# A change to a kernel

A Trainium2 kernel in raw Bass. Each change is traced through the code before it is run; then its result is given, and at the end why.

## The inputs

From the reference program:

~~~python
D_MODEL = 1024
BATCH = 1
SEQ = 512
DEPTH = 2
DEC_BATCH = 8
DEC_SEQ = 1
PAST_LEN = 4096
PAGE_SIZE = 128
N_META = 16
N_MIXERS = 2
N_RET_LAYERS = (DEPTH + 1) // 2
N_CONV_LAYERS = DEPTH // 2
RET_HEADS = 4
RET_DK = D_MODEL // RET_HEADS
RET_DV = 2 * RET_DK
RET_VDIM = RET_HEADS * RET_DV
RET_IN = 2 * D_MODEL + 2 * RET_VDIM
RET_CHUNK = 128
ROPE_BASE = 10000.0
CONV_DIM = D_MODEL
CONV_WIDTH = 3
D_FF = 2816
FFN_CONV_WIDTH = 3
NORM_EPS = 1e-6
GN_EPS = 1e-6
kernel_name = "retnet_shortconv_convffn_decoder_step"
_drawn_inputs = setup_inputs
def setup_inputs(seed: int = 0) -> dict:
    key = jax.random.key(seed)
    ks = jax.random.split(key, 20)
    nrm = jax.random.normal
    f32 = jnp.float32
    return {
        "x_prompt": nrm(ks[0], (BATCH, SEQ, D_MODEL), f32),
        "x_sample": nrm(ks[1], (DEC_BATCH, DEC_SEQ, D_MODEL), f32),
        "state_ret": 0.05 * nrm(ks[2], (N_RET_LAYERS, DEC_BATCH, RET_HEADS, RET_DK, RET_DV), f32),
        "state_conv": nrm(ks[3], (N_CONV_LAYERS, DEC_BATCH, CONV_WIDTH - 1, CONV_DIM), f32),
        "state_ffn": nrm(ks[4], (DEPTH, DEC_BATCH, FFN_CONV_WIDTH - 1, D_FF), f32),
        "meta_tokens": nrm(ks[5], (N_META, D_MODEL), f32),
        "norm_mix": 1.0 + 0.05 * nrm(ks[6], (DEPTH, D_MODEL), f32),
        "norm_ffn": 1.0 + 0.05 * nrm(ks[7], (DEPTH, D_MODEL), f32),
        "norm_final": 1.0 + 0.05 * nrm(ks[8], (D_MODEL,), f32),
        "w_ret_in": nrm(ks[9], (N_RET_LAYERS, D_MODEL, RET_IN), f32) * D_MODEL ** -0.5,
        "w_ret_out": nrm(ks[10], (N_RET_LAYERS, RET_VDIM, D_MODEL), f32) * RET_VDIM ** -0.5,
        "w_sc_in": nrm(ks[11], (N_CONV_LAYERS, D_MODEL, 3 * CONV_DIM), f32) * D_MODEL ** -0.5,
        "w_sc_conv": nrm(ks[12], (N_CONV_LAYERS, CONV_WIDTH, CONV_DIM), f32) * CONV_WIDTH ** -0.5,
        "w_sc_out": nrm(ks[13], (N_CONV_LAYERS, CONV_DIM, D_MODEL), f32) * CONV_DIM ** -0.5,
        "w_ffn_in": nrm(ks[14], (DEPTH, D_MODEL, 2 * D_FF), f32) * D_MODEL ** -0.5,
        "w_ffn_conv": nrm(ks[15], (DEPTH, FFN_CONV_WIDTH, D_FF), f32) * FFN_CONV_WIDTH ** -0.5,
        "b_ffn_conv": 0.02 * nrm(ks[16], (DEPTH, D_FF), f32),
        "w_ffn_out": nrm(ks[17], (DEPTH, D_FF, D_MODEL), f32) * D_FF ** -0.5,
    }
def setup_inputs(seed=0):
    import zlib
    import numpy as np
    out = dict(_drawn_inputs(seed))
    spreads = {}
    factors = {'b_ffn_conv': 3.849}
    for name, (base, spread) in spreads.items():
        noise = np.random.default_rng([zlib.crc32(name.encode()), seed]).standard_normal(out[name].shape)
        drawn = base * np.exp(spread * noise) if base else spread * noise
        out[name] = __import__('jax').numpy.asarray(drawn.astype(out[name].dtype))
    for name, factor in factors.items():
        out[name] = (out[name] * factor).astype(out[name].dtype)
    return out
~~~

## The kernel

This version passes the check below. Parts that the changes do not touch are left out, as marked.

~~~python
from contextlib import ExitStack
import numpy as np
import concourse.bass as bass
from concourse import mybir
F32 = mybir.dt.float32
F32R = mybir.dt.float32r
ACT = mybir.ActivationFunctionType
ALU = mybir.AluOpType
P = 128
D = 1024
KD = D // P
N_META, SEQ, NB = 16, 512, 8
TP = N_META + SEQ
T = TP + NB
HEADS, DK, DV = 4, 256, 512
VDIM = HEADS * DV
DFF = 2816
JF = DFF // P
PAST = 4096
EPS = 1e-6
BLK = [(128 * j, min(128, TP - 128 * j)) for j in range(5)]
PCOL = [0, 528, 928, 1200, 1344]
PTOT = 1368
TILE = 32
C_RET = 8
N_RET = T - C_RET
N_SC = T - 12
UNIT = 1024
NR, NS = 2, 4
U_HEAD = 16
U_FFN_IN = [HEADS * U_HEAD, HEADS * U_HEAD + 44 + 22 + 24 + 8]
U_FFN_OUT = [u + 44 for u in U_FFN_IN]
U_SC_IN = U_FFN_OUT[0] + 22
U_SC_OUT = U_SC_IN + 24
U_ALL = U_FFN_OUT[1] + 22
X_SETUP = 0
PAIR_A, PAIR_B = (1, 2), (0, 3)
PAIRS = (PAIR_A, PAIR_B)
INNER = (1, 2, 3, 1)
DOWN = PAIR_A + PAIR_B
XW_RET = X_SETUP + 8 * HEADS
XW_FFN = [XW_RET + 8, XW_RET + 24]
XW_SC = XW_RET + 16
N_CONST = 7
K_LAG = 2
Z_AT = (2, 4, 7, 8)
SEED = 3
FF_CONV, FF_BIAS, FF_ROWS = 32, 38, 40
D_MIX, D_FFN, D_FINAL, D_CONV, D_STATE, D_ROWS = 0, 2, 4, 5, 8, 24
def build(nc, io):
    ctx = ExitStack()
    def sem(name):
        return ctx.enter_context(nc.semaphore(name))
    def sb(name, shape, dt=F32, scope=ctx):
        return scope.enter_context(nc.sbuf_tensor(name, shape, dt))
    with ctx:
        X = sb("x_res", [P, KD, T])
        with ExitStack() as s0:
            YT = sb("y_t", [P, KD, 520], scope=s0)
        HH = sb("h_hi", [P, KD * T + P], F32R)
        HL = sb("h_lo", [P, KD * T + P], F32R)
        RAW = sb("w_raw", [P, NR, UNIT])
        WH = sb("w_hi", [P, NS, UNIT], F32R)
        WL = sb("w_lo", [P, NS, UNIT], F32R)
        TMP = sb("tmp", [P, 5, T])
        R = sb("rms", [P, T])
        RN = sb("rms_rows", [P, 5])
        CF = sb("ffn_consts", [P, JF, FF_ROWS])
        CD = sb("model_consts", [P, KD, D_ROWS])
        GF = [sb(f"ffn_last{l}", [P, 10, JF]) for l in range(2)]
        GC = sb("conv_last", [P, 10, KD])
        IDENT = sb("ident", [P, P])
        MEAN_D = sb("mean_d", [P, P])
        MEAN_V = sb("mean_v", [P, P])
        EPST = sb("eps", [P, 1])
        SEEDT = sb("seed", [P, 8])
        SEL = sb("row_sum", [P, NB])
        PS = ctx.enter_context(nc.psum_tensor("ps", [P, 8, 512], F32))
        VSCR = nc.dram_tensor("v_scratch", (NB, DV), F32, kind="Internal").ap()
        with ExitStack() as s1:
            SQ = sb("x_squares", [P, KD, T], scope=s1)
        with ExitStack() as s2:
            with ExitStack() as s3:
                VB = sb("v_bcast", [P, NB, DV], scope=s3)
            ZRH = sb("ret_z_hi", [P, 4, N_RET], F32R, scope=s2)
            ZRL = sb("ret_z_lo", [P, 4, N_RET], F32R, scope=s2)
            S = sb("state_ring", [P, 4, 2 * DV], scope=s2)
            KV = sb("kv_out", [P, 2, DV], scope=s2)
            Q = sb("q_rot", [P, 2, T], scope=s2)
            K = sb("k_rot", [P, 2, T], scope=s2)
            V = sb("v_rows", [P, 5, DV], scope=s2)
            KN = sb("k_rows", [P, 5, DK], scope=s2)
            G = sb("gate", [P, 4 * N_RET], scope=s2)
            PR = sb("scores", [P, PTOT], scope=s2)
            O = sb("ret_out", [P, 4, T], scope=s2)
            OS = sb("dec_out_rows", [P, DV], scope=s2)
            QG = sb("dec_q", [P, 2, NB], scope=s2)
            QM = sb("dec_q_spread", [P, 2, 96], scope=s2)
            KD8 = sb("dec_k", [P, 2, NB], scope=s2)
            DEC = sb("decay", [P, TP + 6 + 24], scope=s2)
            COS = sb("cos_r", [P, T], scope=s2)
            SIN = sb("sin_r", [P, T], scope=s2)
        with ExitStack() as s4:
            ZH = sb("z_hi", [P, JF, N_SC], F32R, scope=s4)
            ZL = sb("z_lo", [P, JF, N_SC], F32R, scope=s4)
        with ExitStack() as s5:
            YN = sb("y_rows", [P, 5, D], scope=s5)
# ... lines 108 to 110 left out
        dec_in = sem("dec_in")
        s_in = [sem(f"s_in{r}") for r in range(4)]
        s_out = [sem(f"s_out{r}") for r in range(4)]
        v_sent, kv_sent, copied, sent = (
            sem("v_sent"), sem("kv_sent"), sem("copied"), sem("sent"))
        vb_in = [sem(f"vb_in{half}") for half in range(2)]
        head_stored, rows_seen = sem("head_stored"), sem("rows_seen")
# ... lines 118 to 130 left out
        v_ready, kn_ready, kv_ready = sem("v_ready"), sem("kn_ready"), sem("kv_ready")
        samp_kv, o_ready, os_ready = sem("samp_kv"), sem("o_ready"), sem("os_ready")
        o_sq, g_std, g_silu, z_hi = sem("o_sq"), sem("g_std"), sem("g_silu"), sem("ret_z_hi_ready")
        conv_some, ff_silu, ff_hi = sem("conv_some"), sem("ff_silu"), sem("ff_hi")
# ... lines 135 to 137 left out
        h_lo, ss_sum, r_ready, rn_ready = sem("h_lo_ready"), sem("ss_sum"), sem("r_ready"), sem("rn_ready")
        rope, qm_ready, p_ready, s_upd = sem("rope"), sem("qm_ready"), sem("p_ready"), sem("s_upd")
        ot_read, o_sum, o_cent, o_sum2 = sem("ot_read"), sem("o_sum"), sem("o_cent"), sem("o_sum2")
        g_rs, g_lin, z_mul, z_lo = sem("g_rs"), sem("g_lin"), sem("z_mul"), sem("ret_z_lo_ready")
# ... lines 142 to 147 left out
        def spans(w):
            w0 = w + (-w) % 4
            at = 0 if w0 == w else 512 - w0
            return ((0, at, w0), (1, 0, 2 * w - w0))
        def halves(ap, a=2):
            if a == 2 and spans(ap.shape[-1] // 2)[0][1]:
                return ap
            return ap.rearrange("p (a n) -> p a n", a=a)
        def slot(s, w):
            at = spans(w)[0][1]
            if at:
                return PS[:].rearrange("p b n -> p (b n)")[:, 1024 * s + at:1024 * s + at + 2 * w]
            return PS[:, 2 * s:2 * s + 2, 0:w]
        def h_cols(t, k, c, n):
            return t[:, k * T + c:k * T + c + n]
        w_all = io["w_units"]
        block = ctx.enter_context(nc.Block())
        @block.gpsimd
        def _(pool):
            pool.memset(IDENT[:], 0.0).then_inc(const_ready, 1)
            pool.memset(MEAN_D[:], 1.0 / D).then_inc(const_ready, 1)
            pool.memset(MEAN_V[:], 1.0 / DV).then_inc(const_ready, 1)
            pool.memset(EPST[:], EPS).then_inc(const_ready, 1)
            pool.memset(HH[:, KD * T:].bitcast(F32), 0.0).then_inc(const_ready, 1)
            pool.memset(HL[:, KD * T:].bitcast(F32), 0.0).then_inc(const_ready, 1)
            pool.wait_ge(const_ready, 1)
            pool.affine_select(out=IDENT[:], in_=IDENT[:], compare_op=ALU.not_equal, fill=1.0, base=0,
                               pattern=[[-1, P]], channel_multiplier=1).then_inc(const_ready, 1)
            pool.memset(SEEDT[:, 0:1], 0.0).then_inc(unit_done, NS)
            pool.memset(SEEDT[:, 1:2], 0.0).then_inc(hi_ready, NR)
            pool.memset(SEEDT[:, 2:3], 0.0).then_inc(lo_ready, NR)
            pool.memset(SEEDT[:, 3:4], 0.0).then_inc(up_read, SEED)
            pool.memset(SEEDT[:, 4:5], 0.0).then_inc(sc_read, SEED)
            pool.memset(QM[:], 0.0).then_inc(const_ready, 1)
        @block.sync
        def _(sp):
            def load(c, m=0, i=0):
                need = m * i + (c + 1)
                sp.wait_ge(hi_ready, need)
                sp.wait_ge(lo_ready, need)
                if c == U_SC_IN + 4:
                    sp.sem_inc(head_stored, 1)
                src = w_all[bass.ds(m * i + c, 1)].rearrange("o p n -> (o p) n")
                sp.dma_start(RAW[:, c % NR, :], src).then_inc(raw_in[c % NR], 16)
            def in_heads(h, n):
                load(n, U_HEAD, h)
            def x_tile(k):
                sp.dma_start(X[:, k, :], io["x_all"][:, k, :]).then_inc(x_in[k], 16)
            st_in = io["state_ret"][0].rearrange("b h (i e) v -> b h i (e v)", e=2)
            st_out = io["ret_s"][0].rearrange("b h (i e) v -> b h i (e v)", e=2)
            kv_dst = io["ret_p"][0, 0].rearrange("h (i e) v -> h i (e v)", e=2)
            sp.dma_start(RAW[:, 0, 0:512], w_all[0, :, 0:512]).then_inc(half_in, 16)
            x_tile(0)
            sp.dma_start(CD[:], io["model_consts"]).then_inc(const_in, 16)
            sp.dma_start(RAW[:, 0, 512:], w_all[0, :, 512:]).then_inc(raw_in[0], 16)
            x_tile(1)
            in_heads(0, 1)
            x_tile(2)
            x_tile(3)
            in_heads(0, 2)
            x_tile(4)
            in_heads(0, 3)
            for k in range(5, KD):
                x_tile(k)
            sp.dma_start(COS[:], io["cos"]).then_inc(tab_in, 16)
            sp.dma_start(SIN[:], io["sin"]).then_inc(tab_in, 16)
            sp.dma_start(CF[:], io["ffn_consts"]).then_inc(ffn_in, 16)
            def head(h, first):
                for n in range(4 if first else 0, 6):
                    in_heads(h, n)
                if first:
                    sp.wait_ge(ss_sum, 7)
                sp.dma_start(DEC[:], io["decay"][bass.ds(h, 1)].rearrange("o p n -> (o p) n")).then_inc(dec_in, 16)
                for b in range(4):
                    sp.dma_start(S[:, b, :], st_in[b, bass.ds(h, 1)].rearrange("o p n -> (o p) n")).then_inc(s_in[b], 16)
                for n in range(6, 14):
                    in_heads(h, n)
                sp.wait_ge(v_ready, 3 * h + 1)
                sp.dma_start(VSCR, V[16:24, 4, :]).then_inc(v_sent, 16)
                sp.wait_ge(v_sent, 16 * h + 16)
                for half in range(2):
                    b = half * NB // 2
                    sp.dma_start(VB[:, b:b + NB // 2, :], VSCR[b:b + NB // 2, :].partition_broadcast(P)).then_inc(vb_in[half], 16)
                def store(b):
                    sp.wait_ge(s_upd, 8 * h + (b + 1))
                    sp.dma_start(st_out[b, bass.ds(h, 1)].rearrange("o p n -> (o p) n"), S[:, b % 4, :]).then_inc(s_out[b % 4], 16)
                def reload(f):
                    sp.wait_ge(s_out[f], 32 * h + 16)
                    sp.dma_start(S[:, f, :], st_in[f + 4, bass.ds(h, 1)].rearrange("o p n -> (o p) n")).then_inc(s_in[f], 16)
                for b in range(4):
                    store(b)
                    if b > 0:
                        reload(b - 1)
                reload(3)
                sp.wait_ge(kv_ready, h + 1)
                sp.dma_start(kv_dst[bass.ds(h, 1)].rearrange("o p n -> (o p) n"),
                             KV[:].rearrange("p e v -> p (e v)")).then_inc(kv_sent, 16)
                for b in range(4, NB):
                    store(b)
                sp.wait_ge(kv_sent, 16 * h + 16)
                sp.sem_inc(head_stored, 1)
                for r in range(4):
                    sp.wait_ge(s_out[r], 32 * h + 32)
                sp.sem_inc(head_stored, 1)
                for n in range(14, 16):
                    in_heads(h, n)
            head(0, True)
            with sp.Fori(1, HEADS) as h:
                head(h, False)
            for l in range(2):
                sp.dma_start(io["ffn_s0"][l], io["state_ffn"][l, :, 1, :]).then_inc(copied, 16)
            sp.dma_start(io["conv_s0"], io["state_conv"][0, :, 1, :]).then_inc(copied, 16)
            def ffn_units(l):
                with sp.Fori(0, JF // 2) as i:
                    for n in range(4):
                        load(U_FFN_IN[l] + n, 4, i)
                for n in range(22):
                    load(U_FFN_OUT[l] + n)
                    if n == 4:
                        sp.wait_ge(gf_kept, JF * (l + 1))
                        sp.dma_start(io["ffn_last"][l], GF[l][:].rearrange("p t j -> p (t j)")).then_inc(sent, 16)
            ffn_units(0)
            with sp.Fori(0, 4) as i:
# ... lines 271 to 274 left out
            sp.wait_ge(gc_kept, KD)
            sp.dma_start(io["conv_last"], GC[:].rearrange("p t j -> p (t j)")).then_inc(sent, 16)
            ffn_units(1)
            for b in range(4):
                sp.wait_ge(y_out, b + 1)
                sp.wait_ge(end_act, b + 1)
                sp.dma_start(io["y_prompt"][0, P * b:P * (b + 1), :], YN[:, b, :]).then_inc(sent, 16)
            sp.wait_ge(y_out, 6)
            sp.dma_start(io["y_sample"][:, 0, :], YN[0:NB, 4, :]).then_inc(sent, 16)
            sp.wait_ge(copied, 48)
            sp.wait_ge(sent, 16 * (5 + 2 + 1))
        @block.tensor
        def _(pe):
            mm = pe.matmul
            def three(s, w, lhs, xh, xl, first, last):
                wh, wl = lhs
                for n, (a, b) in enumerate(((wh, xh), (wh, xl), (wl, xh))):
                    lo = 0
                    for half, at, n_col in spans(w):
                        out = mm(PS[:, 2 * s + half, at:at + n_col], a, b[:, lo:lo + n_col],
                                 start=first and n == 0, stop=last and n == 2)
                        lo += n_col
                return out
            def unit_ready(c, m=0, i=0):
                pe.wait_ge(lo_ready, m * i + (NR + c + 1))
            def lhs_pair(c, kk, e):
                lo = kk * 256 + e * P
                return WH[:, c % NS, lo:lo + P], WL[:, c % NS, lo:lo + P]
# ... lines 303 to 315 left out
            def statistic(s, ones, src, w):
                lo = 0
                for half, at, n_col in spans(w):
                    out = mm(PS[:, 2 * s + half, at:at + n_col], ones[:], src[:, lo:lo + n_col], start=True, stop=True)
                    lo += n_col
                return out
            def norm_statistic(norm, x_all, n):
                pe.wait_ge(ss_sum, 7 * (norm + 1))
                pe.wait_ge(x_written, x_all)
                statistic(3, MEAN_D, TMP[:, 2, 0:n], n // 2).then_inc(stat_done, 1)
            def first_qk():
                pe.wait_ge(const_ready, N_CONST)
                def part(c, slot_no, k, e):
                    return three(slot_no, T // 2, lhs_pair(c, k % 4, e), h_cols(HH, k, 0, T), h_cols(HL, k, 0, T),
                                 k == 0, k == KD - 1)
# ... lines 331 to 355 left out
                out.then_inc(unit_done, 1)
                pe.wait_ge(ss_sum, 7)
                pe.wait_ge(rope, 4)
                statistic(1, MEAN_D, TMP[:, 2, :], T // 2).then_inc(stat_done, 1)
# ... lines 360 to 362 left out
                out.then_inc(rows_stat, 1)
            def head(h, first, last):
                if first:
                    first_qk()
# ... lines 367 to 399 left out
                for j, (m0, mn) in enumerate(BLK):
                    if j == 0:
                        pe.wait_ge(v_some, 2 * h + 1)
                        pe.wait_ge(v_ready, 3 * h + 2)
                    if j == 1:
                        pe.wait_ge(v_some, 2 * h + 2)
                        pe.wait_ge(v_ready, 3 * h + 3)
                    for e in range(2):
                        if j == 0:
# ... lines 409 to 425 left out
                def samples(b0):
                    for c in range(4):
                        pe.wait_ge(s_in[c], 32 * h + 4 * b0 + 16)
                    for e in range(2):
                        for c in range(4):
                            at = (b0 + c) * NB
                            out = mm(PS[TILE * c:TILE * c + TILE, 1, :], QM[:, e, at:at + TILE], S[:, c, e * DV:(e + 1) * DV],
                                     start=b0 == 0 and e == 0, stop=b0 == 4 and e == 1)
                    out.then_inc(samp_done, 4)
# ... lines 435 to 437 left out
                for dt in range(4):
                    if dt == 2:
                        pe.wait_ge(kv_ready, h + 1)
                    if dt == 3:
                        pe.wait_ge(o_ready, 4 * h + 1)
# ... lines 443 to 454 left out
                def gate_part(u, slots, kk, e):
                    k = 4 * (u % 2) + kk
                    return three(slots[e], N_RET // 2, lhs_pair(u, kk, e), h_cols(HH, k, C_RET, N_RET),
                                 h_cols(HL, k, C_RET, N_RET), k == 0, k == KD - 1)
# ... lines 459 to 520 left out
            def ffn(l, norm):
                c0, n_in = (8, 528) if l == 0 else (12, 524)
                w, wo = n_in // 2, (n_in - 4) // 2
                u0 = U_FFN_IN[l]
                x_all = XW_RET if l == 0 else XW_SC
                def body(i, first):
                    if first:
                        pe.wait_ge(x_written, x_all - 2)
                        pair_of_k(c0, PAIR_A, u0, w, h_ready=8 * norm, between=lambda: norm_statistic(norm, x_all, n_in))
                        pe.wait_ge(rstd, norm + 1)
                    else:
                        pe.wait_ge(up_read, 2 * i + (JF * l + SEED))
                        pair_of_k(c0, PAIR_A, u0, w, 4, i)
                        pe.wait_ge(gate_read, 2 * i + JF * l)
                    pair_of_k(c0, PAIR_B, u0 + 2, w, 4, i)
                body(0, True)
                with pe.Fori(1, JF // 2) as i:
                    body(i, False)
                for n in range(22):
                    g, v = divmod(n, 11)
                    c = U_FFN_OUT[l] + n
                    unit_ready(c)
                    order = [(kk, t) for kk in range(2) for t in range(4)]
                    if v == 10:
                        order = [(kk, t) for t in range(4) for kk in range(2)]
                    for kk, t in order:
                        j = 2 * v + kk
                        if g == 0 and t == 0:
                            pe.wait_ge(ff_lo, JF * l + 8 * l + j + 1)
                        if j == 0:
                            if g == 1:
                                pe.wait_ge(x_written, XW_FFN[l] - 8 + t + 1)
                            elif t == 0:
                                pe.wait_ge(up_read, JF * (l + 1) + SEED)
                            elif t >= 2:
                                pe.wait_ge(gate_read, JF * (l + 1) + t - 3)
                        at = kk * 512 + t * P
                        out = three(DOWN[t], wo, (WH[:, c % NS, at:at + P], WL[:, c % NS, at:at + P]),
                                    ZH[:, j, 0:2 * wo], ZL[:, j, 0:2 * wo], j == 0, j == JF - 1)
                        if v == 10 and kk == 1 and t < 3:
                            out.then_inc(down_done, 1)
                    out.then_inc(unit_done, 1)
# ... lines 563 to 598 left out
            ffn(1, 3)
            def y_rows(bank, b, half):
                n = P if b < 4 else NB
                for k in range(4 * half, 4 * half + 4):
                    if b == 0:
                        pe.wait_ge(y_ready, k + 1)
                    out = pe.transpose(PS[0:n, bank, (k % 4) * P:(k % 4 + 1) * P], YT[:, k, b * P:b * P + n], IDENT[:])
                out.then_inc(y_t, 1)
# ... lines 607 to 610 left out
            for b in range(3):
                y_rows((0, 1, 6)[b], b, 1)
            pe.wait_ge(ss_sum, 35)
            for b in range(5):
                n = P if b < 4 else NB
# ... lines 616 to 623 left out
        def _(act):
            fn = act.activation
            def split_hi(c, m=0, i=0):
                act.wait_ge(unit_done, m * i + (c + 1))
                rounds = c // NR + 1
                act.wait_ge(raw_in[c % NR], (16 * m // NR) * i + 16 * rounds)
                fn(WH[:, c % NS, :], RAW[:, c % NR, :], ACT.Copy).then_inc(hi_ready, 1)
            def norm_tile(k, norm, c, n, g):
                if g is not None:
                    fn(h_cols(HH, k, c, n), X[:, k, c:c + n], ACT.Copy, scale=CD[:, k, g:g + 1]).then_inc(h_hi, 1)
                else:
                    fn(YT[:, k, :], X[:, k, c:c + n], ACT.Copy, scale=CD[:, k, D_FINAL:D_FINAL + 1]).then_inc(y_ready, 1)
                if k >= 2:
                    act.wait_ge(ss_sum, 7 * norm + k - 1)
                fn(TMP[:, k % 2, 0:n], X[:, k, c:c + n], ACT.Square).then_inc(h_sq, 1)
            def root(s, w, dst, done):
                fn(dst, slot(s, w), ACT.Sqrt, bias=EPST[:]).then_inc(done, 1)
# ... lines 641 to 645 left out
            def square_x(k):
                fn(SQ[:, k, :], X[:, k, :], ACT.Square).then_inc(h_sq, 1)
            for k in range(KD):
# ... lines 649 to 654 left out
                if k in (1, 3, 4):
                    split_hi((1, 2, 3)[k // 2 if k < 4 else 2])
                if k > 0:
                    square_x(k - 1)
# ... lines 659 to 668 left out
            def head(h, first, last):
                for n in range(3 if first else 0, 5):
                    split_hi(n + NS, U_HEAD, h)
                for n in range(5, 7):
# ... lines 673 to 675 left out
                for b in (4, 0, 3):
                    n = P if b < 4 else 24
                    fn(V[0:n, b, :], PS[0:n, (2, 3, 4, 5, 0)[b], :], ACT.Copy, scale=RN[0:n, b:b + 1]).then_inc(v_ready, 1)
                split_hi(7 + NS, U_HEAD, h)
                act.wait_ge(dec_in, 16 * h + 16)
                act.wait_ge(knat_done, 2 * h + 1)
                for j, (m0, mn) in enumerate(BLK):
                    if j == 4:
                        act.wait_ge(knat_done, 2 * h + 2)
                    src = PS[0:mn, (6, 6, 7, 7, 1)[j], (j % 2) * DK:(j % 2 + 1) * DK]
                    fn(KN[0:mn, j, :], src, ACT.Copy, scale=DEC[0:mn, TP + j:TP + j + 1]).then_inc(kn_ready, 1)
                def outer(b):
                    if b in (0, NB // 2):
                        act.wait_ge(vb_in[b // (NB // 2)], 16 * h + 16)
                    if b >= 2:
                        act.wait_ge(s_upd, 8 * h + (b - 1))
                    for e in range(2):
                        at = (b % 2) * 1024 + e * DV
                        fn(G[:, at:at + DV], VB[:, b, :], ACT.Copy, scale=KD8[:, e, b:b + 1]).then_inc(samp_kv, 1)
                outer(0)
                outer(1)
                act.wait_ge(kv_done, h + 1)
                fn(KV[:], PS[:, 6:8, :], ACT.Copy).then_inc(kv_ready, 1)
                outer(2)
                outer(3)
                for dt in range(4):
                    act.wait_ge(inner_done, 4 * h + (dt + 1))
                    fn(halves(O[:, dt, :]), slot(INNER[dt], 268), ACT.Copy).then_inc(o_ready, 1)
                    if dt < 2:
                        outer(dt + 4)
                act.wait_ge(samp_done, 8 * h + 8)
                fn(OS[:], PS[:, 1, :], ACT.Copy).then_inc(os_ready, 1)
                outer(6)
                outer(7)
                split_hi(8 + NS, U_HEAD, h)
                for dt in range(4):
                    act.wait_ge(o_cent, 4 * h + (dt + 1))
                    fn(TMP[:, dt, 0:N_RET], O[:, dt, C_RET:], ACT.Square).then_inc(o_sq, 1)
                split_hi(9 + NS, U_HEAD, h)
                act.wait_ge(gstat_done, 2 * h + 2)
                root(3, N_RET // 2, halves(TMP[:, 4, 0:N_RET]), g_std)
                def silu(t):
                    act.wait_ge(g_lin, 4 * h + (t + 1))
                    g = G[:, t * N_RET:(t + 1) * N_RET]
                    fn(g, g, ACT.Silu).then_inc(g_silu, 1)
                def z_round(dt):
                    act.wait_ge(z_mul, 8 * h + Z_AT[dt])
                    fn(ZRH[:, dt, :], O[:, dt, C_RET:], ACT.Copy).then_inc(z_hi, 1)
# ... lines 724 to 728 left out
                silu(3)
                z_round(2)
                z_round(3)
                split_hi(10 + NS, U_HEAD, h)
                split_hi(11 + NS, U_HEAD, h)
                for p in range(4):
                    if not (last and p == 3):
                        split_hi(12 + p + NS, U_HEAD, h)
                    if last:
                        for k in (2 * p, 2 * p + 1):
                            act.wait_ge(x_written, XW_RET - 8 + k + 1)
                            norm_tile(k, 1, C_RET, N_RET, D_FFN)
                if last:
                    split_hi(15 + NS, U_HEAD, h)
            head(0, True, False)
            with act.Fori(1, HEADS - 1) as h:
                head(h, False, False)
            head(HEADS - 1, False, True)
            def ffn(l, norm_no):
                c0, n_in = (8, 528) if l == 0 else (12, 524)
                n_out, u0 = n_in - 4, U_FFN_IN[l]
                def body(i, first):
                    split_hi(u0 + NS, 4, i)
                    if first:
                        act.wait_ge(stat_done, norm_no + 1)
                        root(3, n_in // 2, halves(R[:, c0:]), rstd)
                    split_hi(u0 + 1 + NS, 4, i)
                    for t in range(2):
                        act.wait_ge(up_read, 2 * i + (JF * l + SEED + t + 1))
                        j = 2 * i + t
                        fn(TMP[:, 2 + t, 0:n_out - NB], TMP[:, t, 2:n_out - 6], ACT.Identity,
                           bias=CF[:, bass.ds(j, 1), FF_BIAS + l], scale=CF[:, bass.ds(j, 1), FF_CONV + 3 * l]).then_inc(conv_some, 1)
                        fn(TMP[:, 2 + t, n_out - NB:n_out], CF[:, bass.ds(j, 1), 16 * l:16 * l + NB].rearrange("p o b -> p (o b)"),
                           ACT.Copy).then_inc(conv_some, 1)
                    split_hi(u0 + 2 + NS, 4, i)
                    for t in range(2):
                        act.wait_ge(conv_sum, 4 * i + (2 * JF * l + 3 + t))
                        fn(TMP[:, 2 + t, 0:n_out], TMP[:, 2 + t, 0:n_out], ACT.Silu).then_inc(ff_silu, 1)
                    split_hi(u0 + 3 + NS, 4, i)
                    for t in range(2):
                        act.wait_ge(ff_mul, 2 * i + (JF * l + t + 1))
                        fn(ZH[:, bass.ds(2 * i + t, 1), 0:n_out].rearrange("p o n -> p (o n)"), TMP[:, 2 + t, 0:n_out],
                           ACT.Copy).then_inc(ff_hi, 1)
                body(0, True)
                with act.Fori(1, JF // 2) as i:
                    body(i, False)
            def down_norm(l, norm_no, c, n, g):
                for m in range(22):
                    if m % 11 == 10:
                        for k in range(4 * (m // 11), 4 * (m // 11) + 4):
                            act.wait_ge(x_written, XW_FFN[l] - 8 + k + 1)
                            norm_tile(k, norm_no, c, n, g)
                    c_u = U_FFN_OUT[l] + m + NS
                    if c_u < U_ALL:
                        split_hi(c_u)
            ffn(0, 1)
            down_norm(0, 2, 12, N_SC, D_MIX + 1)
            def sc_body(i, first):
                for pair in range(2):
# ... lines 788 to 792 left out
                    for t in range(2):
                        j = 4 * i + 2 * pair + t
                        act.wait_ge(sc_read, 12 * i + (SEED + 6 * pair + 3 + t))
                        fn(TMP[:, 2 + t, 2:N_SC - NB], TMP[:, t, 0:N_SC - NB - 2], ACT.Copy,
                           scale=CD[:, bass.ds(j, 1), D_CONV]).then_inc(conv_some, 1)
                        fn(TMP[:, 2 + t, N_SC - NB:N_SC], CD[:, bass.ds(j, 1), D_STATE:D_STATE + NB].rearrange("p o b -> p (o b)"),
                           ACT.Copy).then_inc(conv_some, 1)
# ... lines 800 to 826 left out
        def _(dve):
            tt, ts, stt = dve.tensor_tensor, dve.tensor_scalar, dve.scalar_tensor_tensor
            def split_lo(c, m=0, i=0):
                dve.wait_ge(hi_ready, m * i + (NR + c + 1))
                tt(WL[:, c % NS, :], RAW[:, c % NR, :], WH[:, c % NS, :].bitcast(F32), ALU.subtract).then_inc(lo_ready, 1)
            def norm_tile(k, norm, c, n, g):
                if g is not None:
                    dve.wait_ge(h_hi, 8 * norm + k + 1)
                    stt(h_cols(HL, k, c, n), X[:, k, c:c + n], CD[:, k, g:g + 1], h_cols(HH, k, c, n).bitcast(F32),
                        ALU.mult, ALU.subtract).then_inc(h_lo, 1)
                dve.wait_ge(h_sq, 8 * norm + k + 1)
                if k == 1:
                    tt(TMP[:, 2, 0:n], TMP[:, 0, 0:n], TMP[:, 1, 0:n], ALU.add).then_inc(ss_sum, 1)
                elif k > 1:
                    dve.wait_ge(ss_sum, 7 * norm + k - 1)
                    tt(TMP[:, 2, 0:n], TMP[:, 2, 0:n], TMP[:, k % 2, 0:n], ALU.add).then_inc(ss_sum, 1)
            dve.wait_ge(const_ready, N_CONST)
            for r in (0, 4):
# ... lines 845 to 848 left out
            for k in range(KD):
# ... lines 850 to 858 left out
                if k >= 2:
                    dve.wait_ge(h_sq, k)
                    if k == 2:
                        tt(TMP[:, 2, :], SQ[:, 0, :], SQ[:, 1, :], ALU.add).then_inc(ss_sum, 1)
                    else:
                        dve.wait_ge(ss_sum, k - 2)
                        tt(TMP[:, 2, :], TMP[:, 2, :], SQ[:, k - 1, :], ALU.add).then_inc(ss_sum, 1)
            dve.wait_ge(h_sq, KD)
            dve.wait_ge(ss_sum, KD - 2)
            tt(TMP[:, 2, :], TMP[:, 2, :], SQ[:, KD - 1, :], ALU.add).then_inc(ss_sum, 1)
            n_prep = 0
            def prepare(dst, s0, s1, w0, w1, bias, n):
# ... lines 871 to 883 left out
            def prepare_all():
                dve.wait_ge(ffn_in, 16)
                for l in range(2):
                    st = CF[:, :, 16 * l:16 * l + 16].rearrange("p j (b r) -> p j r b", r=2)
                    w0 = FF_CONV + 3 * l
                    prepare(CF[:, :, 16 * l:16 * l + NB], st[:, :, 0, :], st[:, :, 1, :], CF[:, :, w0:w0 + 1],
                            CF[:, :, w0 + 1:w0 + 2], CF[:, :, FF_BIAS + l:FF_BIAS + l + 1], JF)
                st = CD[:, :, D_STATE:D_STATE + 16].rearrange("p j (b r) -> p j r b", r=2)
                prepare(CD[:, :, D_STATE:D_STATE + NB], st[:, :, 0, :], st[:, :, 1, :], CD[:, :, D_CONV:D_CONV + 1],
                        CD[:, :, D_CONV + 1:D_CONV + 2], None, KD)
            split_lo(NS)
            dve.wait_ge(tab_in, 32)
            def first_scale():
                dve.wait_ge(rstd, 1)
                dve.reciprocal(R[:], R[:]).then_inc(r_ready, 1)
                dve.wait_ge(rows_rstd, 2)
                dve.reciprocal(RN[:, 0:4], RN[:, 0:4]).then_inc(rn_ready, 1)
                dve.reciprocal(RN[0:24, 4:5], RN[0:24, 4:5]).then_inc(rn_ready, 1)
                dve.wait_ge(r_ready, 1)
                for t in (Q, K):
                    for e in range(2):
                        tt(t[:, e, :], t[:, e, :], R[:], ALU.mult).then_inc(qk_scaled, 1)
                tt(COS[:], COS[:], R[:], ALU.mult).then_inc(cr_ready, 1)
                tt(SIN[:], SIN[:], R[:], ALU.mult).then_inc(cr_ready, 1)
            def head(h, first, last):
                def rotate(dst, slots, scale, at):
                    p0, p1 = slot(slots[0], T // 2), slot(slots[1], T // 2)
                    t0, t1 = TMP[:, 0, :], TMP[:, 1, :]
                    for out, src, tab in ((dst[:, 0, :], p0, COS), (t0, p1, SIN), (dst[:, 1, :], p0, SIN), (t1, p1, COS)):
                        stt(halves(out), src, scale, halves(tab[:]), ALU.mult, ALU.mult).then_inc(rope, 1)
                    dve.wait_ge(rope, 12 * h + (at + 4))
                    tt(dst[:, 0, :], dst[:, 0, :], t0, ALU.subtract).then_inc(rope, 1)
                    tt(dst[:, 1, :], dst[:, 1, :], t1, ALU.add).then_inc(rope, 1)
# ... lines 917 to 939 left out
                dve.wait_ge(const_ready, N_CONST + 1)
                dve.wait_ge(dec_in, 16 * h + 16)
                dve.tensor_copy(KD8[:], K[:, :, TP:T]).then_inc(qm_ready, 1)
                ts(QG[:], Q[:, :, TP:T], DEC[:, TP + 5:TP + 6], None, ALU.mult).then_inc(qm_ready, 1)
                dve.wait_ge(qm_ready, 3 * h + 2)
                dve.tensor_copy(QM[:, :, 0:NB * NB:NB + 1], QG[:]).then_inc(qm_ready, 1)
# ... lines 946 to 952 left out
                dve.wait_ge(score_done, 3 * h + 1)
                tt(halves(PR[:, 0:TP]), slot(1, 264), halves(DEC[:, 0:TP]), ALU.mult).then_inc(p_ready, 1)
                dve.wait_ge(score_done, 3 * h + 2)
                tt(PR[:, 528:928], PS[:, 4, 0:400], DEC[:, 0:400], ALU.mult).then_inc(p_ready, 1)
                tt(PR[:, 928:1200], PS[:, 5, 0:272], DEC[:, 0:272], ALU.mult).then_inc(p_ready, 1)
                dve.wait_ge(score_done, 3 * h + 3)
                tt(PR[:, 1200:1344], PS[:, 0, 0:144], DEC[:, 0:144], ALU.mult).then_inc(p_ready, 1)
                tt(PR[0:24, 1344:1368], PS[0:24, 0, 144:168], DEC[0:24, TP + 6:TP + 30], ALU.mult).then_inc(p_ready, 1)
                def channel_sum(cols, at):
                    acc = TMP[:, 4, cols.start - C_RET:cols.stop - C_RET]
                    tt(acc, O[:, 0, cols], O[:, 1, cols], ALU.add).then_inc(o_sum, 1)
                    for dt in range(2, 4):
                        dve.wait_ge(o_sum, 6 * h + (at + dt - 1))
                        tt(acc, acc, O[:, dt, cols], ALU.add).then_inc(o_sum, 1)
                def update(b):
                    dve.wait_ge(s_in[b % 4], 32 * h + 16 * (b // 4 + 1))
                    dve.wait_ge(samp_kv, 16 * h + (2 * b + 2))
                    dve.wait_ge(samp_done, 8 * h + 4 * (b // 4 + 1))
                    at = (b % 2) * 1024
                    stt(S[:, b % 4, :], S[:, b % 4, :], DEC[:, TP + 5:TP + 6], G[:, at:at + 1024], ALU.mult, ALU.add).then_inc(s_upd, 1)
                for b in range(4):
                    update(b)
# ... lines 975 to 994 left out
                def gate_linear(t):
                    tt(halves(G[:, t * N_RET:(t + 1) * N_RET]), slot((PAIR_A + PAIR_B)[t], N_RET // 2), halves(R[:, C_RET:]),
                       ALU.mult).then_inc(g_lin, 1)
                def normalise(dt):
                    tt(O[:, dt, C_RET:], O[:, dt, C_RET:], TMP[:, 4, 0:N_RET], ALU.mult).then_inc(z_mul, 1)
                def z_product(dt):
                    dve.wait_ge(g_silu, 4 * h + (dt + 1))
                    dve.wait_ge(z_mul, 8 * h + (1, 3, 5, 6)[dt])
                    tt(O[:, dt, C_RET:], O[:, dt, C_RET:], G[:, dt * N_RET:(dt + 1) * N_RET], ALU.mult).then_inc(z_mul, 1)
                def z_rest(dt):
                    dve.wait_ge(z_hi, 4 * h + (dt + 1))
                    tt(ZRL[:, dt, :], O[:, dt, C_RET:], ZRH[:, dt, :].bitcast(F32), ALU.subtract).then_inc(z_lo, 1)
# ... lines 1007 to 1047 left out
            def ffn(l, norm_no):
                c0, n_in = (8, 528) if l == 0 else (12, 524)
                n_out, w, u0 = n_in - 4, n_in // 2, U_FFN_IN[l]
                def body(i, first):
                    split_lo(u0 + NS, 4, i)
                    if first:
                        dve.wait_ge(rstd, norm_no + 1)
                        dve.reciprocal(R[:, c0:], R[:, c0:]).then_inc(r_ready, 1)
                        dve.wait_ge(r_ready, norm_no + 1)
                        if l == 1:
                            dve.wait_ge(ff_hi, JF + 8)
                    else:
                        dve.wait_ge(ff_hi, 2 * i + (JF + 8) * l)
                    dve.wait_ge(unit_done, 4 * i + (u0 + NS + 2))
                    for t in range(2):
                        tt(halves(TMP[:, t, 0:n_in]), slot(PAIR_A[t], w), halves(R[:, c0:]), ALU.mult).then_inc(up_read, 1)
                    split_lo(u0 + 1 + NS, 4, i)
                    for t in range(2):
                        j = 2 * i + t
                        dve.wait_ge(up_read, 2 * i + (JF * l + SEED + t + 1))
                        ts(GF[l][:, :, bass.ds(j, 1)].rearrange("p n o -> p (n o)"), TMP[:, t, n_in - 10:n_in], 1.0, None, ALU.mult).then_inc(gf_kept, 1)
                        dve.wait_ge(conv_some, 4 * i + ((2 * JF + 16) * l + 2 * t + 2))
                        stt(TMP[:, 2 + t, 0:n_out - NB], TMP[:, t, 3:n_out - 5], CF[:, bass.ds(j, 1), FF_CONV + 3 * l + 1],
                            TMP[:, 2 + t, 0:n_out - NB], ALU.mult, ALU.add).then_inc(conv_sum, 1)
                    for t in range(2):
                        j = 2 * i + t
                        dve.wait_ge(conv_sum, 4 * i + (2 * JF * l + 2))
                        stt(TMP[:, 2 + t, 0:n_out], TMP[:, t, 4:n_in], CF[:, bass.ds(j, 1), FF_CONV + 3 * l + 2],
                            TMP[:, 2 + t, 0:n_out], ALU.mult, ALU.add).then_inc(conv_sum, 1)
                    split_lo(u0 + 2 + NS, 4, i)
                    dve.wait_ge(conv_sum, 4 * i + (2 * JF * l + 4))
                    dve.wait_ge(unit_done, 4 * i + (u0 + NS + 4))
                    for t in range(2):
                        tt(halves(TMP[:, t, 0:n_in]), slot(PAIR_B[t], w), halves(R[:, c0:]), ALU.mult).then_inc(gate_read, 1)
                    split_lo(u0 + 3 + NS, 4, i)
                    for t in range(2):
                        dve.wait_ge(gate_read, 2 * i + (JF * l + t + 1))
                        dve.wait_ge(ff_silu, 2 * i + (JF * l + t + 1))
                        tt(TMP[:, 2 + t, 0:n_out], TMP[:, 2 + t, 0:n_out], TMP[:, t, 4:n_in], ALU.mult).then_inc(ff_mul, 1)
                    for t in range(2):
                        dve.wait_ge(ff_hi, 2 * i + ((JF + 8) * l + t + 1))
                        z = bass.ds(2 * i + t, 1)
                        tt(ZL[:, z, 0:n_out].rearrange("p o n -> p (o n)"), TMP[:, 2 + t, 0:n_out],
                           ZH[:, z, 0:n_out].rearrange("p o n -> p (o n)").bitcast(F32), ALU.subtract).then_inc(ff_lo, 1)
                body(0, True)
                with dve.Fori(1, JF // 2) as i:
                    body(i, False)
# ... lines 1095 to 1116 left out
            def sc_body(i, first):
                w = N_SC // 2
                for pair in range(2):
# ... lines 1120 to 1140 left out
                    for t in range(2):
                        j = 4 * i + 2 * pair + t
                        dve.wait_ge(sc_read, 12 * i + (SEED + n0 + 3 + t))
                        ts(GC[:, :, bass.ds(j, 1)].rearrange("p n o -> p (n o)"), TMP[:, t, N_SC - 10:N_SC], 1.0, None, ALU.mult).then_inc(gc_kept, 1)
                        dve.wait_ge(conv_some, 8 * i + (2 * JF + 4 * pair + 2 * t + 2))
                        a = TMP[:, 2 + t, 2:N_SC - NB]
                        stt(a, TMP[:, t, 1:N_SC - NB - 1], CD[:, bass.ds(j, 1), D_CONV + 1], a, ALU.mult, ALU.add).then_inc(sc_step, 1)
                    dve.wait_ge(sc_step, 12 * i + (2 + n0 + 2))
                    for t in range(2):
                        j = 4 * i + 2 * pair + t
                        a = TMP[:, 2 + t, 2:N_SC]
                        stt(a, TMP[:, t, 2:N_SC], CD[:, bass.ds(j, 1), D_CONV + 2], a, ALU.mult, ALU.add).then_inc(sc_step, 1)
                    dve.wait_ge(sc_step, 12 * i + (2 + n0 + 4))
                    for t in range(2):
# ... lines 1155 to 1190 left out
            for half in range(2):
                dve.wait_ge(y_t, 9 + half)
                ts(YN[0:NB, 4, 512 * half:512 * half + 512], PS[0:NB, 2 + half, :], RN[0:NB, 4:5], None, ALU.mult).then_inc(y_out, 1)
def shape_constants():
    pos = np.concatenate([np.arange(TP), np.full(NB, PAST)]).astype(np.float32)
# ... lines 1196 to 1201 left out
    decay = np.zeros((HEADS, P, TP + 6 + 24), np.float32)
# ... lines 1203 to 1214 left out
    def put(u, block):
        rows, cols = block.shape
        units[u] = block.reshape(rows // P, P, cols).transpose(1, 0, 2).reshape(P, UNIT)
# ... lines 1218 to 1243 left out
def feature_major(rows):
    n, width = rows.shape
    return rows.reshape(n, width // P, P).transpose(2, 1, 0)
_INS = ["state_ret", "state_conv", "state_ffn"]
_OUTS = [("y_prompt", (1, SEQ, D)), ("y_sample", (NB, 1, D)), ("ret_p", (1, 1, HEADS, DK, DV)),
         ("ret_s", (1, NB, HEADS, DK, DV)), ("ffn_last", (2, P, 10 * JF)), ("conv_last", (P, 10 * KD)),
         ("ffn_s0", (2, NB, DFF)), ("conv_s0", (NB, D))]
def kernel(**inputs):
# ... lines 1252 to 1254 left out
    arrays, io = {}, {}
# ... lines 1256 to 1264 left out
    for name, a in given.items():
        a = np.ascontiguousarray(a)
        arrays[f"in_{name}_dram"] = a
        io[name] = nc.dram_tensor(f"in_{name}_dram", a.shape, mybir.dt.from_np(a.dtype), kind="ExternalInput").ap()
    for name, shape in _OUTS:
        io[name] = nc.dram_tensor(f"out_{name}_dram", shape, F32, kind="ExternalOutput").ap()
# ... lines 1271 to 1279 left out
~~~

## The check

Each version is built for the chip and then run in the instruction-level simulator with its race detector on. The run must end, and the outputs must be finite and agree with the reference within bounds. A version can fail by a data race, a semaphore race, a deadlock, NaN or inf, wrong values, a read of memory that it has not written, or a refusal by the build. The simulator fills memory that was never written with NaN and refuses most reads of bytes that still belong to an earlier tile.

## Change 1, to the kernel above

~~~diff
--- before.py
+++ after.py
@@ -179,6 +179,44 @@
             pool.memset(SEEDT[:, 3:4], 0.0).then_inc(up_read, SEED)
             pool.memset(SEEDT[:, 4:5], 0.0).then_inc(sc_read, SEED)
             pool.memset(QM[:], 0.0).then_inc(const_ready, 1)
+            st_in = io["state_ret"][0].rearrange("b h (i e) v -> b h i (e v)", e=2)
+            st_out = io["ret_s"][0].rearrange("b h (i e) v -> b h i (e v)", e=2)
+            kv_dst = io["ret_p"][0, 0].rearrange("h (i e) v -> h i (e v)", e=2)
+            def head(h, first):
+                if first:
+                    pool.wait_ge(ss_sum, 7)
+                pool.dma_start(DEC[:], io["decay"][h]).then_inc(dec_in, 16)
+                for b in range(4):
+                    pool.dma_start(S[:, b, :], st_in[b, h]).then_inc(s_in[b], 16)
+                pool.wait_ge(v_ready, 3 * h + 1)
+                pool.dma_start(VSCR, V[16:24, 4, :]).then_inc(v_sent, 16)
+                pool.wait_ge(v_sent, 16 * h + 16)
+                for half in range(2):
+                    b = half * NB // 2
+                    pool.dma_start(VB[:, b:b + NB // 2, :], VSCR[b:b + NB // 2, :].partition_broadcast(P)).then_inc(vb_in[half], 16)
+                def store(b):
+                    pool.wait_ge(s_upd, 8 * h + (b + 1))
+                    pool.dma_start(st_out[b, h], S[:, b % 4, :]).then_inc(s_out[b % 4], 16)
+                def reload(f):
+                    pool.wait_ge(s_out[f], 32 * h + 16)
+                    pool.dma_start(S[:, f, :], st_in[f + 4, h]).then_inc(s_in[f], 16)
+                for b in range(4):
+                    store(b)
+                    if b > 0:
+                        reload(b - 1)
+                reload(3)
+                pool.wait_ge(kv_ready, h + 1)
+                pool.dma_start(kv_dst[h],
+                             KV[:].rearrange("p e v -> p (e v)")).then_inc(kv_sent, 16)
+                for b in range(4, NB):
+                    store(b)
+                pool.wait_ge(kv_sent, 16 * h + 16)
+                pool.sem_inc(head_stored, 1)
+                for r in range(4):
+                    pool.wait_ge(s_out[r], 32 * h + 32)
+                pool.sem_inc(head_stored, 1)
+            for h in range(HEADS):
+                head(h, h == 0)
         @block.sync
         def _(sp):
             def load(c, m=0, i=0):
@@ -193,9 +231,6 @@
                 load(n, U_HEAD, h)
             def x_tile(k):
                 sp.dma_start(X[:, k, :], io["x_all"][:, k, :]).then_inc(x_in[k], 16)
-            st_in = io["state_ret"][0].rearrange("b h (i e) v -> b h i (e v)", e=2)
-            st_out = io["ret_s"][0].rearrange("b h (i e) v -> b h i (e v)", e=2)
-            kv_dst = io["ret_p"][0, 0].rearrange("h (i e) v -> h i (e v)", e=2)
             sp.dma_start(RAW[:, 0, 0:512], w_all[0, :, 0:512]).then_inc(half_in, 16)
             x_tile(0)
             sp.dma_start(CD[:], io["model_consts"]).then_inc(const_in, 16)
@@ -213,43 +248,7 @@
             sp.dma_start(SIN[:], io["sin"]).then_inc(tab_in, 16)
             sp.dma_start(CF[:], io["ffn_consts"]).then_inc(ffn_in, 16)
             def head(h, first):
-                for n in range(4 if first else 0, 6):
-                    in_heads(h, n)
-                if first:
-                    sp.wait_ge(ss_sum, 7)
-                sp.dma_start(DEC[:], io["decay"][bass.ds(h, 1)].rearrange("o p n -> (o p) n")).then_inc(dec_in, 16)
-                for b in range(4):
-                    sp.dma_start(S[:, b, :], st_in[b, bass.ds(h, 1)].rearrange("o p n -> (o p) n")).then_inc(s_in[b], 16)
-                for n in range(6, 14):
-                    in_heads(h, n)
-                sp.wait_ge(v_ready, 3 * h + 1)
-                sp.dma_start(VSCR, V[16:24, 4, :]).then_inc(v_sent, 16)
-                sp.wait_ge(v_sent, 16 * h + 16)
-                for half in range(2):
-                    b = half * NB // 2
-                    sp.dma_start(VB[:, b:b + NB // 2, :], VSCR[b:b + NB // 2, :].partition_broadcast(P)).then_inc(vb_in[half], 16)
-                def store(b):
-                    sp.wait_ge(s_upd, 8 * h + (b + 1))
-                    sp.dma_start(st_out[b, bass.ds(h, 1)].rearrange("o p n -> (o p) n"), S[:, b % 4, :]).then_inc(s_out[b % 4], 16)
-                def reload(f):
-                    sp.wait_ge(s_out[f], 32 * h + 16)
-                    sp.dma_start(S[:, f, :], st_in[f + 4, bass.ds(h, 1)].rearrange("o p n -> (o p) n")).then_inc(s_in[f], 16)
-                for b in range(4):
-                    store(b)
-                    if b > 0:
-                        reload(b - 1)
-                reload(3)
-                sp.wait_ge(kv_ready, h + 1)
-                sp.dma_start(kv_dst[bass.ds(h, 1)].rearrange("o p n -> (o p) n"),
-                             KV[:].rearrange("p e v -> p (e v)")).then_inc(kv_sent, 16)
-                for b in range(4, NB):
-                    store(b)
-                sp.wait_ge(kv_sent, 16 * h + 16)
-                sp.sem_inc(head_stored, 1)
-                for r in range(4):
-                    sp.wait_ge(s_out[r], 32 * h + 32)
-                sp.sem_inc(head_stored, 1)
-                for n in range(14, 16):
+                for n in range(4 if first else 0, 16):
                     in_heads(h, n)
             head(0, True)
             with sp.Fori(1, HEADS) as h:
~~~

### Trace

1. The diff, hunk by hunk.
 - Hunk 1: Pool gains the three DRAM views and a Python-unrolled `head(h, first)` for h = 0..3. It touches DEC, S, V (read), VSCR, VB, KV (read), and `dec_in`, `s_in`, `v_sent`, `vb_in`, `s_out`, `kv_sent`, `head_stored`.
 - Hunk 2: the views leave SP.
 - Hunk 3: SP's head becomes only weight loads n = 4 or 0 up to 15. Its waits on `ss_sum`, `v_ready`, `v_sent`, `s_upd`, `s_out`, `kv_ready` and `kv_sent` go, as do its two `head_stored` increments per head.

2. Operands. `st_in[b, h]` is [128, 1024], matching `S[:, b, :]`. `kv_dst[h]` is [128, 1024] against KV [128, 2·512]. `io["decay"][h]` is [128, 558], and DEC is TP+6+24 = 558 wide. All are fp32 on both sides, DRAM or SBUF, with no PSUM. A plain DMA from Pool is the software path and is legal. Each moved semaphore is fed by Pool DMAs only, in multiples of 16. No space is added.

3. First trip, h = 0. SQ is 8·540·4 = 17280 B and shares its base with s2. VB is 16384 B, ZRH plus ZRL 17024 B, so S starts at 17024 and overlaps SQ's last 256 B. Could S be loaded over live squares? `pool.wait_ge(ss_sum, 7)` follows the last SQ read. Closed. DEC lies beyond SQ. Pool's QM memset precedes its head code and touches other bytes.

4. DEC reuse, h = 0 to 1. Pool writes DEC for head 1 after `s_out` reaches 32 on all four. The eighth store waited for `s_upd` ≥ 8. Update 7 waited for `samp_kv` ≥ 16, which ACT reached after its KN copies that read DEC, and the printed DVE reads of DEC for PR and QG precede the updates in its FIFO. The printed readers are covered. DVE's lines 975 to 994 are left out.

5. S ring. Reload f waits for `s_out[f]` ≥ 32h+16. For h = 1, f = 0 this is 48: 32 from head 0 plus store 0. The next head waits for 32h+32, both stores of each slot. PE reads of S finish before `samp_done`, awaited by each update. Last trip h = 3: 128 on each. Counts agree and slots are ordered.

6. VB reuse. ZRH and ZRL alias VB. PE reads them in head h's output units, while Pool now loads VB for head h+1 once `v_ready` ≥ 3(h+1)+1. SP formerly came there behind weight loads through n = 13. Does the weaker path suffice? The first `v_ready` increment is the V copy of block 4, which reads a head h+1 PE product; PE matmuls complete in program order, after head h's output projection. The wait before that copy is in the omitted ACT lines, but its PSUM data dependence is necessary for the unchanged code. This closes.

7. V and VSCR. The V read into VSCR is awaited by `v_sent` 16h+16, then VB goes out, `vb_in` rises and ACT waits for it in `outer(0)`. ACT's next V copy is later in its order. VSCR's next write comes after `s_upd` 8h+8, behind both `vb_in` waits. Ordered.

8. KV between heads. Head h's KV DMA reads KV; ACT overwrites it in head h+1. The old path ran from SP's `kv_sent` wait through weight loads and `raw_in`. Is there a new one? Pool waits `kv_sent`, then issues DEC for h+1, and ACT waits `dec_in` ≥ 16(h+1)+16 before its KV copy. Closed for h = 0, 1, 2.

9. After the last head the DEC handoff of step 8 has no successor. s4 reuses s2's base. ZH row j spans 528·4 = 2112 B. S occupies bytes 17024 to 33408, so ZH j = 8 (16896 to 19008) reaches into it, and rows up to j = 15 do too. KV occupies 33408 to 37504, under j = 15 to 17. What orders ACT's `fn(ZH[:, bass.ds(2 * i + t, 1), 0:n_out]...)` at i = 4 behind the DMA reading S for head 3?

10. Before the change SP waited `kv_sent` ≥ 64 and `s_out[r]` ≥ 128 before loading units 62 and 63 and all FFN units. ACT's `split_hi` waits `raw_in`, which carried those completions to the ZH write. Now SP passes straight from unit 61 to 63 to the FFN loads, with waits on `hi_ready` and `lo_ready` only.

11. Other candidates for that edge. ACT's FFN body waits for `unit_done`, `raw_in`, `stat_done`, `up_read`, `conv_sum`, `ff_mul`; DVE's for `hi_ready`, `rstd`, `r_ready`, `unit_done`, `up_read`, `conv_some`, `conv_sum`, `gate_read`, `ff_silu`, `ff_hi`. None comes from a Pool DMA completion. `s_upd` shows only that an update finished and permits the store to start; the store's SBUF read may still be in progress. `vb_in` and `s_in` are earlier. Apart from `s_out` and `kv_sent` themselves, which no printed line outside Pool waits for, the only carrier is `head_stored`, now incremented by Pool, 8 in all. No printed line waits for it, and the FFN bodies are printed whole. A wait may stand in the left-out lines of `head`; it cannot be assumed.

12. `head_stored` has two incrementing engines now: Pool, and SP at `c == U_SC_IN + 4`. Formerly one queue gave them a fixed order. SP reaches its increment after the first FFN, without a printed wait on Pool's eighth. Whether a wait can be met by either kind again depends on unseen waits. An omitted last-head wait for 8 would order both this and step 11.

13. Deadlock. SP's stream has fewer waits than before. Pool waits on compute products that need weights, which SP supplies without waiting on Pool. S, DEC and VB arrive from Pool after `ss_sum` and `v_ready`, neither of which needs Pool's later work. `s_upd` for b = 4 needs reload 0, issued after store 1 is queued. No cycle is printed. The final `sent` count 16·8 excludes moved DMAs.

14. Weighing. Values and counts hold, and the transitions between heads are covered. The lost edge is from head 3's S and KV store DMAs to the FFN's writes of ZH over the same bytes. Actual timing would probably keep them apart, but a detector judges order, and the printed code gives none. The doubt is a possible omitted wait on `head_stored`, which would restore it. The forecast is a data race, with a semaphore race on `head_stored` behind it.

Verdict before the run: it fails with a data race (chance of passing: 42 in 100).

### Result

The version failed with a data race.

~~~text
RaceCondition: Single-core race (core 0)
WRITE(z_hi) without proper synchronization with prior op READ(state_ring) that updates s_out0 to 128, but this WRITE only waited on s_out0 >= 112. The prior op is SDMA packets on SWDGE queue 0 (qPoolDynamic) engines 0,1,2,3,4,5,6,7,8,9,10,11,12,13,14,15 (#80 on engine 0).
Prior Instruction I-227 :  PL DMACopy wait:S[s_upd]>=29 out=[dt.float32@out_ret_s_dram_set+2490368:[[1024, 128], [1, 1024]]] in=[dt.float32@state_ring_set:[[4096, 128], [1, 1024]]] queue=qPoolDynamic mode=Copy oob_is_err=True cce_op=AluOpType.bypass single_packet=False ant_dge_precooked=False  update:S[s_out0]+=16
Current Instruction I-8854 : ACT Activation out=[dt.float32r@z_hi_set:R[Activation_tmp_8852][[11528, 128], [1, 524]]] in=[dt.float32@tmp_set+1072:[[2680, 128], [1, 524]], 0, 1, 0] func=ActivationFunctionType.Copy  update:S[ff_hi]++1
~~~

## Trying a fix

Steps 9 to 11 found this fault. The write of `z_hi` into `ZH` is ordered only behind `s_out0` 112, while head 3's store of b = 4 (`s_upd` 29) takes `s_out0` to 128. `sp.wait_ge(head_stored, 8)` before the FFN loads restores that edge, also for `KV`, and orders the increments of step 12.

~~~diff
--- before.py
+++ after.py
@@ -266,4 +266,5 @@
                         sp.wait_ge(gf_kept, JF * (l + 1))
                         sp.dma_start(io["ffn_last"][l], GF[l][:].rearrange("p t j -> p (t j)")).then_inc(sent, 16)
+            sp.wait_ge(head_stored, 8)
             ffn_units(0)
             with sp.Fori(0, 4) as i:
~~~

Pool's eighth increment follows `kv_sent` 64 and `s_out` 128 on all four slots. SP waits for it before unit 64, and ACT waits for `raw_in` of unit 71 before its first `ZH` write. SP's own increment comes later, so the count is unambiguous. Deadlock is unlikely: units up to 63 are already queued, more than the old order supplied before the stores. A left-out waiter on `head_stored` remains the main risk. Chance of passing: 88 in 100.

The patched version passed the check.

The patch cures the fault: the run confirms it in the simulator, and the patched version was not run on a chip. The transfers stay on Pool. Given up is the freedom of SP to start the FFN weight loads while head 3's stores are in flight; units 62 and 63 stay free of that wait. The same wait on ACT before its first `ZH` write would be another place to mend (not run).

## Why change 1 failed

The deciding rule, from the Trainium skill's DMA page, is that only the full completion increment shows that a DMA has finished. Before the change, SP's own waits on `s_out` and `kv_sent` stood ahead of units 62 and 63, and `raw_in` handed them to ACT. A chip has the same missing order, so ZH could corrupt the stored state. The long stretch of work between makes a hit improbable (not run).

The trace in hindsight. The forecast was right. Steps 9 to 11 decided it.
Step 2: "Each moved semaphore is fed by Pool DMAs only, in multiples of 16" is false for `head_stored`, which Pool and SP raise by 1 with `sem_inc`, as step 12 sees; it holds for the others.
Step 3: "8·540·4 = 17280" is false. T = 536, so SQ is 17152 B. "ZRH plus ZRL 17024 B" is 16896, and S starts there; the 256 B overlap stands.
Step 9: "528·4 = 2112 B" is false as the span of a row. N_SC = 524 gives 2096 B. Row 8 is 16768 to 18864, S is 16896 to 33280 and KV is 33280 to 37376. The rows named still overlap.
Step 13: "which SP supplies without waiting on Pool" holds only for SP's direct waits. SP waits for `hi_ready`, and ACT reaches `split_hi(8 + NS, U_HEAD, h)` only behind its waits on Pool's `dec_in` and `vb_in`. The conclusion that no cycle is printed stands.
Step 14: "with a semaphore race on `head_stored` behind it" is not borne out by a run. The failing run reported only the data race, and the patched version keeps both incrementing engines but puts SP's increment after Pool's eight.
Steps 11 and 12 left open a wait on `head_stored`; the failing run shows that none orders this store. Step 6 rested partly on left-out lines, and the patched version supports it.

To carry over. When DMAs and their completion waits move to another queue, follow each completion past the last loop trip to the first write that reuses the buffer's memory under another name. Transitions between trips may stay ordered through a next trip's load that the final trip lacks.
